# A change to a kernel

A Trainium2 kernel in raw Bass. Each change is traced through the code before it is run; then its result is given, and at the end why.

## The inputs

From the reference program:

~~~python
D_MODEL = 1024
BATCH = 1
SEQ = 512
DEPTH = 1
N_META = 16
BLOCK_Q = 128
EPS = 1e-6
NEG_INF = -1e30
SSM_WIDTH = D_MODEL // 2
SSM_GROUP = 16
SSM_GROUPS = SSM_WIDTH // SSM_GROUP
SSM_STATE = 64
DT_MIN = 1e-3
DT_MAX = 1e-1
ATT_HEADS = 4
QK_DIM = 64
V_DIM = 2 * QK_DIM
ATT_WIDTH = ATT_HEADS * V_DIM
QK_COLS = ATT_HEADS * 2 * QK_DIM
IN_COLS = SSM_WIDTH + 2 * QK_COLS + ATT_WIDTH + 2 * D_MODEL
SPLITS = (SSM_WIDTH,
          SSM_WIDTH + QK_COLS,
          SSM_WIDTH + 2 * QK_COLS,
          SSM_WIDTH + 2 * QK_COLS + ATT_WIDTH,
          SSM_WIDTH + 2 * QK_COLS + ATT_WIDTH + D_MODEL)
D_FF = ((8 * D_MODEL // 3 + 127) // 128) * 128
CONV_W = 3
DEPTH_2 = 2
CHUNK = 64
D_MIX = D_MODEL
GROUP_W = D_MIX // 4
NORM_EPS = 1e-6
MASK_VALUE = -1e30
GATE_FLOOR = 1e-20
A_KERNEL = 31
B_HEADS = 4
B_DK = GROUP_W // B_HEADS
B_DV = GROUP_W // B_HEADS
C_HEADS = 4
C_HEADDIM = GROUP_W // C_HEADS
C_GROUPS = 2
C_STATE = 128
C_CONV = 4
D_HEADS = 4
D_Q_RANK = 256
def setup_inputs(seed=0):
    out = dict(first_inputs(seed))
    for name, value in second_inputs(seed + 1).items():
        if name != "x":
            out[name + "_2"] = value
    return out
def setup_inputs(seed=0):
    import zlib
    import numpy as np
    out = dict(_drawn_inputs(seed))
    spreads = {}
    factors = {'ssm_a_re': 8.0,
     'ssm_a_im': 2.803,
     'ssm_log_dt': 2.808,
     'ssm_b_re': 3.942,
     'ssm_b_im': 3.935,
     'ssm_c_re': 3.981,
     'ssm_c_im': 3.941,
     'ssm_glu_b': 8.0,
     'q_norm_g': 4.218,
     'k_norm_g': 4.335,
     'subln_g': 3.981,
     'conv_b': 6.959,
     'post_norm_g_2': 3.042,
     'a_dw_b_2': 4.817,
     'a_ln_g_2': 8.0,
     'a_ln_b_2': 8.0,
     'a_pw_b_2': 5.95,
     'b_norm_g_2': 6.365,
     'c_norm_g_2': 3.848,
     'd_qa_g_2': 8.0,
     'd_kva_g_2': 8.0}
    for name, (base, spread) in spreads.items():
        noise = np.random.default_rng([zlib.crc32(name.encode()), seed]).standard_normal(out[name].shape)
        drawn = base * np.exp(spread * noise) if base else spread * noise
        out[name] = jnp.asarray(drawn.astype(out[name].dtype))
    for name, factor in factors.items():
        out[name] = (out[name] * factor).astype(out[name].dtype)
    return out
~~~

## The kernel

This version passes the check below. Parts that the changes do not touch are left out, as marked.

~~~python
from contextlib import ExitStack
import numpy as np
import concourse.bass as bass
from concourse import mybir
F32 = mybir.dt.float32
I32 = mybir.dt.int32
ACT = mybir.ActivationFunctionType
ALU = mybir.AluOpType
AX = mybir.AxisListType
P = 128
D = 1024
KD = D // P
NMETA = 16
SEQ = 512
T = SEQ + NMETA
H = T // 2
WSLOTS = 4
EPS = 1e-6
NFF = 22
FF0 = 12 + 4 + 16 + 2 + 8 + 8
# ... lines 21 to 34 left out
VEC2 = [("pre", 8), ("post", 8), ("dww", 2 * (TAPS + 1)), ("dwb", 2), ("lng", 2), ("lnb", 2), ("pwb", 2), ("lbl", 4),
        ("bng", 2), ("ccw", 24), ("ccb", 6), ("dtb", 1), ("alog", 1), ("dsk", 2), ("cng", 2), ("qag", 2), ("kvg", 1), ("isl", 1)]
CONSTS = [("ident", P), ("ones", P), ("pair64", P), ("mult", 28), ("lvl", 256), ("dist", T), ("mlamask", SEQ), ("causal", P),
# ... lines 38 to 47 left out
PHASE1 = ["u0", "u1", "u2", "u3", "q0", "q1", "nq0", "q2", "nq1", "q3", "nq2", "k0", "nq3", "tr0", "tr1", "tr2", "tr3",
# ... lines 49 to 56 left out
SWQ, SWR, SWK, SWV, SWP = 0, 768, 1024, 1280, 1536
WO = 4
UP1 = WO + NFF
def product_order():
    order = [(0, x) for x in (0, 3, 1, 2, 4, 5, 6)] + [(1, x) for x in range(7)]
    order += [(i, x) for i in (2, 3) for x in (0, 1, 2, 5, 6)] + [(2, 3), ("n", 0), (2, 4), (3, 3), (3, 4)]
    order += [(4, 0), (5, 0), ("n", 1), (4, 1), (5, 1)] + [(i, x) for i in (4, 5) for x in (4, 3, 2, 5, 6)]
    return order + [(i, x) for i in range(6, UP1 + 4) for x in range(7)]
def numbered(keys):
# ... lines 66 to 75 stand in the diff
    def __call__(self, name, add=1):
        self.base[name] = self.base.get(name, 0) + add
        return self.now(name)
    def now(self, name):
        return self.sems[name], self.base.get(name, 0)
def build(nc, a, out):
    with ExitStack() as ctx:
        def sb(name, shape, dt=F32):
            return ctx.enter_context(nc.sbuf_tensor(name, shape, dt))
        SEMS = {}
# ... lines 86 to 89 left out
        for b in range(8):
            sem(f"ba{b}")
# ... lines 92 to 100 left out
        for k in range(WSLOTS):
            sem(f"w_ready{k}")
            sem(f"w_free{k}")
        for name in ("par_in", "cst_in", "sc_far", "g_full", "ones_in", "eps_ready", "v_zero", "v_ready", "v_part", "o_turned", "v_fold", "s5_dt", "ys_gelu",
                     "out_done", "dve_step", "act_step", "pool_step", "sq_ready", "rms_root", "hn_ready", "s5_x", "s5_ph",
# ... lines 106 to 113 left out
        ring = sb("ring", [P, WSLOTS, 1024])
        X = sb("X", [P, KD, T])
        HN = sb("HN", [P, KD, T])
        R = sb("R", [P, T])
# ... lines 118 to 122 left out
        def c(name, lo=0, n=None, rows=P):
            s, e = CC[name]
            return cst[0:rows, s + lo:e if n is None else s + lo + n]
# ... lines 126 to 147 left out
        SS = cut(2 * 4 * (NB4 + 1), 2, 4, NB4 + 1)
# ... lines 149 to 151 left out
        COS = sb("COS", [P, SEQ])
        SIN = sb("SIN", [P, SEQ])
# ... lines 154 to 175 left out
        epsc = sb("epsc", [P, 4])
# ... lines 177 to 187 left out
        SA = cut(2 * 4 * 512, 2, 4, 512)
# ... lines 189 to 191 left out
        UU = cut(2 * 257, 2, 257)
# ... lines 193 to 195 left out
        UW = cut(4 * 257, 4, 257)
# ... lines 197 to 201 left out
        KH = NFF // 2
# ... lines 203 to 213 left out
        XK = X[:, :, NMETA:T]
        SW = V[:].rearrange("p a b -> p (a b)")[:, 0:NSW]
        PAR2 = V[:].rearrange("p a b -> p (a b)")[:, NSW:NSW + LAYERS * NV2].rearrange("p (l c) -> p l c", l=LAYERS)
        def v2(l, name, k=0, m=1, rows=P):
            s_ = V2[name][0] + k
            return PAR2[0:rows, l, s_:s_ + m]
# ... lines 220 to 272 left out
        HF = [slice(0, 256), slice(256, 512)]
        def bank(b):
            return PS[b // 2][:, b % 2, :]
# ... lines 276 to 283 left out
        def _(sp):
            n = Tally("sp", sp, SEMS)
            head = 3 * P + 28
            sp.dma_start(cst[:, 0:head], a["cst"][:, 0:head]).then_inc(SEMS["ones_in"], 16)
# ... lines 288 to 291 left out
            def load(k):
                if k >= WSLOTS:
                    sp.wait_ge(*n(f"w_free{k % WSLOTS}"))
                sp.dma_start(ring[:, k % WSLOTS, :], w[k]).then_inc(SEMS[f"w_ready{k % WSLOTS}"], 16)
# ... lines 296 to 300 left out
            sp.dma_start(cst[:, head:], a["cst"][:, head:]).then_inc(SEMS["cst_in"], 16)
# ... lines 302 to 309 left out
            for h, q in enumerate(HF):
                for t in range(KD):
                    sp.wait_ge(SEMS["x2"], (LAYERS - 1) * 2 * KD + h * KD + t + 1)
                    sp.dma_start(out[t][:, q], XK[:, t, q]).then_inc(SEMS["out_done"], 16)
            sp.wait_ge(SEMS["out_done"], 2 * 16 * KD)
        @block.tensor
        def _(pe):
# ... lines 317 to 320 left out
            def put(p, counted=True):
                pe.wait_ge(*n.now(f"free{p}"))
                if counted:
                    n.base[f"free{p}"] = n.base.get(f"free{p}", 0) + 1
            def slot(k):
                pe.wait_ge(*n(f"w_ready{k}", 16))
            def freed(ins, k):
                ins.then_inc(SEMS[f"w_free{k}"], 1)
            def norm_sum():
                put(0, False)
                for k in (0, 1, 2, 3, KD - 1):
                    if k < 4:
                        pe.wait_ge(*n("sq_ready"))
                    else:
                        pe.wait_ge(*n("sq_sum"))
# ... lines 336 to 420 left out
            over = {(0, 1): 3, (4, 1): 0, (4, 2): 1, (KD - 1, 2): 2}
# ... lines 422 to 452 left out
            def gate_half(k, h):
                if h == 0:
                    slot(k % 4)
                pe.wait_ge(*n.now(f"g_free{h}"))
# ... lines 457 to 534 left out
            for h in range(2):
                pe.wait_ge(*n.now(f"g_free{h}"))
# ... lines 537 to 578 left out
            def bank_free(at):
# ... lines 580 to 588 left out
                elif old[1] in (0, 3):
                    pe.wait_ge(SEMS["snap"], KEPT[old])
                else:
                    pe.wait_ge(SEMS["ff_u"], READ[old])
            half = [slice(14 + 257 * h, 271 + 257 * h) for h in range(2)]
            def product(i, x):
                at = AT[i, x]
                k = FF0 + 2 * (i - WO)
                sa, sv, s_ = k % WSLOTS, (k + 1) % WSLOTS, SA[:, i % 2]
                left = (ring[:, sa, 0:512], ring[:, sa, 512:1024], s_[:, 1], s_[:, 0], s_[:, 3], s_[:, 2], ring[:, sv, 512:1024])[x]
                rows = PJ[:, 12:20, :] if i < WO else HN[:, :, :]
                lo, hi = ([rows[:, r:r + 4, q] for q in half] for r in (0, 4))
# ... lines 601 to 610 left out
                over = []
                if at == 0:
                    over = [(FF0 - 2 * WO - 1) % WSLOTS]
                elif ORDER[at - 1][1] == 6:
                    k0 = FF0 + 2 * (ORDER[at - 1][0] - WO)
                    over = [(k0 + 1) % WSLOTS, k0 % WSLOTS]
                bank_free(at)
                for b in range(4):
                    if i == WO and x in (0, 1, 4):
                        pe.wait_ge(SEMS["hn_ready"], hn0 + {0: 1, 1: 5, 4: 9}[x] + b)
                    ins = mm(PS[at % 8 // 2][:, at % 2, 0:257], left[:, b * P:b * P + P], right[:, b, :], start=(b == 0), stop=(b == 3))
                    if over:
                        freed(ins, over.pop(0))
                ins.then_inc(SEMS["ff_p"], 1)
            def half_sum(h):
                at = AT["n", h]
                bank_free(at)
                pe.wait_ge(*n("sq_sum"))
                pe.wait_ge(SEMS["sq_ready"], n.base["sq_ready"] - (4 if h == 0 else 0))
                for k in range(6 - h, KD):
                    ins = mm(PS[at % 8 // 2][:, at % 2, 0:257], c("ones"), HN[:, k, half[h]], start=(k == 6 - h), stop=(k == KD - 1))
# ... lines 632 to 643 left out
            product(3, 4)
            product(4, 0)
            product(5, 0)
            half_sum(1)
            product(4, 1)
            product(5, 1)
            for i in (4, 5):
                for x in (4, 3, 2, 5, 6):
                    product(i, x)
# ... lines 653 to 669 stand in the diff
                            if steps[q][0] != m:
                                continue
                            b, w0 = steps[q][1], q * P
                            left = (ring[:, sa, w0:w0 + P], ring[:, sa, 512 + w0:512 + w0 + P], SA[:, j % 2, 1, w0:w0 + P],
                                    SA[:, j % 2, 0, w0:w0 + P], SA[:, j % 2, 3, w0:w0 + P], SA[:, j % 2, 2, w0:w0 + P],
                                    ring[:, sv, 512 + w0:512 + w0 + P])[x]
                            right = (hid[:, b, 0:256], hid[:, KH + b, 0:256], hid_t(1, b, 1)[:, 0], hid_t(0, b, 1)[:, 0],
                                     hid[:, KH + b, 256:512], hid_t(2, b, 1)[:, 0], hid_t(3, b, 1)[:, 0])[x]
                            at = AT[UP1 + m, x]
                            if b == 0:
                                bank_free(at)
                            ins = mm(PS[at % 8 // 2][:, at % 2, 0:256], left, right, start=(b == 0), stop=(b == KH - 1))
                            if b == KH - 1:
# ... lines 683 to 690 stand in the diff
                    pe.wait_ge(s, uses)
# ... lines 692 to 708 stand in the diff
                        slot(r)
                        take(b)
                    for i in range(lo, hi):
                        if j == 0:
                            chunk_in(i)
                        ins = mm(bank(b), ring[:, r, i * P:i * P + P], HN[:, i, 0:SEQ], start=(i == 0), stop=(i == KD - 1))
                        if i == 0 or (i == 1 and j == 0 and l == 0):
                            freed(ins, (r - 1 - i) % WSLOTS)
                    if hi == KD:
                        ins.then_inc(SEMS[f"ba{b}"], 1)
                def half(i):
                    part(10 + i // 2, 4 * (i % 2), 4 * (i % 2) + 4)
                def d_sums():
                    pe.wait_ge(*n("d_tok"))
                    take(2)
                    for b in range(2):
                        ins = mm(bank(2), c("ones"), SQD[:, b, :], start=(b == 0), stop=(b == 1))
                    ins.then_inc(SEMS["ba2"], 1)
                    take(3)
                    mm(bank(3), c("ones"), SQD[:, 2, :], start=True, stop=True).then_inc(SEMS["ba3"], 1)
                def d_query(h):
                    x = (6, 7, 2, 3)[h]
                    take(x)
# ... lines 732 to 734 left out
                    ins.then_inc(SEMS[f"ba{x}"], 1)
                def d_swapped():
                    take(5)
# ... lines 738 to 740 left out
                def d_keys(g):
                    for x in range(2):
                        take(4 + 2 * g + x)
                    for x in range(2):
                        b, hk = 4 + 2 * g + x, SWK + (2 * g + x) * 64
                        mm(bank(b)[64 * x:64 * x + 64], SW[:, hk:hk + 64], CK, start=True, stop=True).then_inc(SEMS[f"ba{b}"], 1)
                def d_values():
                    for x in range(2):
# ... lines 749 to 752 left out
                        ins.then_inc(SEMS[f"ba{2 + x}"], 1)
# ... lines 754 to 784 left out
                def b_level(i):
# ... lines 786 to 788 left out
                    for x in range(8):
                        cc, t = x // 4, x % 4
                        for hh in range(2):
# ... lines 792 to 795 left out
                            if x == 7:
                                ins.then_inc(SEMS[f"bd{6 + hh}" if i < 4 else f"ba{6 + hh}"], 1)
                def b_values():
                    pe.wait_ge(*n("b_tok"))
                    for x in range(2):
# ... lines 801 to 804 left out
                        ins.then_inc(SEMS[f"ba{6 + x}"], 1)
                def b_keys():
                    pe.wait_ge(*n("b_mul"))
                    for x in range(2):
# ... lines 809 to 812 left out
                        ins.then_inc(SEMS[f"ba{6 + x}"], 1)
# ... lines 814 to 841 left out
                def b_sums():
                    pe.wait_ge(*n("b_tok"))
                    for cc in range(2):
                        take(4 + cc)
                        mm(bank(4 + cc), c("pair64"), SQB[:, cc, :], start=True, stop=True).then_inc(SEMS[f"ba{4 + cc}"], 1)
# ... lines 847 to 866 left out
                def c_decay():
                    pe.wait_ge(*n("c_mul"))
                    for h in range(4):
                        take(2 + h)
                        mm(bank(2 + h), c("sel4", h * P, P, 4), AC4[0:4, :], start=True, stop=True).then_inc(SEMS[f"ba{2 + h}"], 1)
# ... lines 872 to 892 left out
                def c_states():
                    pe.wait_ge(*n("c_mul"))
                    pe.wait_ge(*n("c_tok"))
                    for x in range(2):
                        take(2 + x)
# ... lines 898 to 902 left out
                def c_out():
                    pe.wait_ge(*n("c_mul", 2))
                    pe.wait_ge(*n("c_cme"))
                    take(6)
                    take(7)
                    for e in range(2):
                        pair = [(g, 2 * g + (g + e) % 2, slice(64 * ((g + e) % 2), 64 * ((g + e) % 2) + 64)) for g in range(2)]
                        for t in range(4):
                            ts_ = slice(t * P, t * P + P)
                            for g, h, rows in pair:
                                ins = mm(bank(6 + g)[rows, ts_], XDT[:, t, h, :], DD[:, h, ts_], start=True, stop=(t == 0))
                            if t == 0:
                                continue
                            for g, h, rows in pair:
                                ins = mm(bank(6 + g)[rows, ts_], HS[:, t - 1, h * 64:h * 64 + 64], EAB[:, h, ts_], start=False, stop=True)
                                if t == 3 and e:
                                    ins.then_inc(SEMS[f"bd{6 + g}"], 1)
                def c_sums():
                    pe.wait_ge(*n("c_tok"))
# ... lines 922 to 933 stand in the diff
                pe.wait_ge(*n("small_in", 16))
                pe.wait_ge(*n("d_mul"))
                d_swapped()
                d_query(0)
                d_query(1)
                part(6)
                d_query(2)
                d_query(3)
                part(7)
# ... lines 943 to 945 left out
                part(8)
                part(9)
                pe.wait_ge(*n("d_tok"))
                pe.wait_ge(*n("d_q"))
                s, uses = n.now("bf4")
# ... lines 951 to 1028 left out
                for i in range(4):
                    j = NPROJ + i
                    slot(j % WSLOTS)
                    take(j % 2)
                    for x, src in enumerate((24, 25, 26, 27, 20, 21, 22, 23)):
# ... lines 1034 to 1036 left out
                        ins = mm(bank(j % 2), ring[:, j % WSLOTS, b * P:b * P + P], PJ2[:, src, :], start=(x == 0), stop=(x == KD - 1))
                        if x == 0:
                            freed(ins, (j - 1) % WSLOTS)
                    ins.then_inc(SEMS[f"ba{j % 2}"], 1)
                def tail(i, h, lo=0, hi=KD):
                    j = NPROJ + i
                    if lo == 0:
                        if h == 0:
                            slot(j % WSLOTS)
                        take(j % 2)
                    for x, src in enumerate((24, 25, 26, 27, 20, 21, 22, 23)):
                        if not lo <= x < hi:
                            continue
                        b = src - 20
# ... lines 1051 to 1069 stand in the diff
                def post_sum(h):
                    take(2)
                    pe.wait_ge(*n("y_sum"))
                    mm(bank(2)[:, 0:256], c("ones"), PJ2[:, KD - 2, HF[h]], start=True, stop=False)
                    pe.wait_ge(*n("y_sq", KD if h == 0 else 4))
                    mm(bank(2)[:, 0:256], c("ones"), PJ2[:, KD - 1, HF[h]], start=False, stop=True).then_inc(SEMS["ba2"], 1)
                def pre_sum(h):
                    take(3)
                    for k in range(KD):
                        pe.wait_ge(*n("sq_ready"))
                        ins = mm(bank(3)[:, 0:256], c("ones"), HN[:, k, HF[h]], start=(k == 0), stop=(k == KD - 1))
                    ins.then_inc(SEMS["ba3"], 1)
# ... lines 1082 to 1091 left out
                if l + 1 < LAYERS:
                    head(0, 0, 0, 4)
                    post_sum(1)
                    head(0, 0, 4, KD)
                    head(1, 0)
                    head(2, 0)
                    pre_sum(1)
                    head(3, 0)
# ... lines 1100 to 1102 left out
        def _(act):
            n = Tally("act", act, SEMS)
            af = nc.scalar.activation
            def step(ins):
                ins.then_inc(SEMS["act_step"], 1)
                act.wait_ge(*n("act_step"))
            def mark(name):
                act.drain().then_inc(SEMS[name], 1)
            act.wait_ge(SEMS["eps_ready"], 1)
            def log_exp():
                nc.scalar.preload_act_table_set("natural_log_exp_and_others")
            def norm(src, ready, nb=2, width=H):
                log_exp()
                for k in range(KD):
                    ready(k)
                    af(HN[:, k, 0:nb * width], src[:, k, :], ACT.Square).then_inc(SEMS["sq_ready"], 1)
                root(nb, width)
            def root(nb=2, width=H):
                act.wait_ge(*n("act_full0"))
                step(af(R[:, 0:nb * width].rearrange("p (a b) -> p a b", a=nb), PS[0][:, 0:nb, 0:width], ACT.Ln,
                        bias=epsc[:, 0:1], scale=1.0 / D))
                af(R[:, 0:nb * width], R[:, 0:nb * width], ACT.Exp, scale=-0.5).then_inc(SEMS["rms_root"], 1)
            log_exp()
            act.wait_ge(SEMS["par_in"], 16)
            af(s5c[:, 0, :], par1[:, V1["ldt"][0]:V1["ldt"][1]], ACT.Exp).then_inc(SEMS["s5_dt"], 1)
            for k in range(KD):
                act.wait_ge(SEMS[f"x_in{k}"], 16)
                af(HN[:, k, :], X[:, k, :], ACT.Square).then_inc(SEMS["sq_ready"], 1)
# ... lines 1131 to 1136 left out
            step(act.drain())
# ... lines 1138 to 1145 left out
            def square(dst):
                step(act.drain())
                af(R[:, :], PJ[:, dst, :], ACT.Square).then_inc(SEMS["qk_sq"], 1)
            def sqroot(name, j):
                p = BANK[name]
                act.wait_ge(*n(f"act_full{p}"))
                af(two(RT[:, j, :]), halves(p), ACT.Ln, bias=epsc[:, 0:1], scale=1.0 / 64).then_inc(SEMS[f"free{p}"], 1)
                step(act.drain())
                af(RT[:, j, :], RT[:, j, :], ACT.Exp, scale=-0.5).then_inc(SEMS["qk_root"], 1)
# ... lines 1155 to 1165 left out
            step(act.drain())
# ... lines 1167 to 1235 left out
            for k in range(2):
                act.wait_ge(*n(f"act_full{k}"))
                af(two(PJ[:, 12 + k, :]), halves(k), ACT.Tanh, scale=0.5).then_inc(SEMS[f"free{k}"], 1)
            act.wait_ge(*n("qk_n"))
            step(act.drain())
            af(PJ[:, 0:4, :], PJ[:, 0:4, :], ACT.Gelu_apprx_tanh).then_inc(SEMS["ys_gelu"], 1)
            def gate(k, h):
                act.wait_ge(*n("g_full"))
                af(PJ[:, 12 + k, h * H:h * H + H], PS[h][:, 1, 0:H], ACT.Tanh, scale=0.5).then_inc(SEMS[f"g_free{h}"], 1)
# ... lines 1245 to 1258 left out
            def weighed(h, t):
# ... lines 1260 to 1263 left out
                af(OR[0:rows, h * 5 + t, :], PS[1][0:rows, 0, 0:P], ACT.Copy, scale=rs).then_inc(SEMS["free1"], 1)
# ... lines 1265 to 1298 left out
            step(act.drain())
            step(af(st[:, OS:OS + 5 * HEADS], st[:, OS:OS + 5 * HEADS], ACT.Ln, bias=epsc[:, 0:1], scale=1.0 / P))
            af(st[:, OS:OS + 5 * HEADS], st[:, OS:OS + 5 * HEADS], ACT.Exp, scale=-0.5).then_inc(SEMS["o_root"], 1)
            gate(15, 1)
            for m in range(4):
                act.wait_ge(*n(f"act_full{m}"))
                af(two(TH[:, m, :]), halves(m), ACT.Tanh, scale=0.5, bias=glub2[:, m:m + 1]).then_inc(SEMS["glu_th"], 1)
            for h in range(HEADS):
                act.wait_ge(*n(f"act_full{h}"))
                af(PJ[:, h + 4, 0:NMETA], ps(h)[:, 0:NMETA], ACT.Copy, scale=lamc[:, 6:7])
                af(PJ[:, h + 4, NMETA:T], ps(h)[:, P:P + SEQ], ACT.Copy, scale=lamc[:, 6:7]).then_inc(SEMS[f"free{h}"], 1)
# ... lines 1310 to 1312 left out
            def square(k, q):
                act.wait_ge(*n("h_ready"))
                af(HN[:, k, q], X[:, k, q], ACT.Square).then_inc(SEMS["sq_ready"], 1)
            def half_rms(h):
                b, q = AT["n", h] % 8, half[h]
                act.wait_ge(*n("act_full0"))
                af(R[:, q], PS[b // 2][:, b % 2, 0:257], ACT.Ln, bias=epsc[:, 0:1], scale=1.0 / D).then_inc(SEMS["n_read"], 1)
                step(act.drain())
                af(R[:, q], R[:, q], ACT.Exp, scale=-0.5).then_inc(SEMS["rms_root"], 1)
# ... lines 1322 to 1324 left out
            def kept(i, x):
                at = AT[i, x]
                act.wait_ge(SEMS["ff_p"], DONE[i, x])
                af(SN[:, i % 2, x // 3], PS[at % 8 // 2][:, at % 2, 0:257], ACT.Copy, scale=0.5 if i < WO else 1.0)\
                    .then_inc(SEMS["snap"], 1)
# ... lines 1330 to 1340 left out
            kept(3, 0)
# ... lines 1342 to 1344 left out
            kept(2, 3)
# ... lines 1346 to 1348 left out
            kept(3, 3)
            square(7, half[1])
            square(6, half[1])
            kept(4, 0)
            kept(5, 0)
            half_rms(1)
            nc.scalar.preload_act_table_set("gelu_apprx_tanh_and_others")
            kept(4, 3)
            gelu()
            kept(5, 3)
            for i in range(6, UP1):
                kept(i, 0)
                gelu()
                kept(i, 3)
            gelu()
            act.wait_ge(*n("d_trig_arg"))
            af(COS[:, :], COS[:, :], ACT.Sin)
            af(SIN[:, :], SIN[:, :], ACT.Sin).then_inc(SEMS["d_trig"], 1)
            kept(UP1, 0)
            kept(UP1, 3)
            def full(b):
                act.wait_ge(*n(f"ba{b}"))
# ... lines 1371 to 1389 stand in the diff
                def head(j, q, w=256):
                    full(j % 2)
                    o = bank(j % 2)[:, 0:w]
                    if j < 3:
                        af(SQD[:, j, q], o, ACT.Square)
                        released(af(PJ2[:, (18, 19, 17)[j], q], o, ACT.Copy), j % 2)
                    else:
                        af(PJ2[:, 16, q], o, ACT.Copy)
                        released(af(KRR[rr, q], o[96:128], ACT.Copy), 1)
                def evac_gate(j, dst, x):
                    full(j % 2)
                    af(GT[x // 2][:, x % 2, :], bank(j % 2), ACT.Tanh, scale=0.5)
                    released(af(PJ2[:, dst, :], bank(j % 2), ACT.Copy), j % 2)
                def swapped():
                    full(5)
                    for h in range(HEADS):
                        ins = af(QR[rr, h, :], bank(5)[32 * h:32 * h + 32], ACT.Copy, scale=-(QKR ** -0.5))
                    released(ins, 5)
                def query(h):
                    x = (6, 7, 2, 3)[h]
                    full(x)
                    released(af(QF[0:QKR, h, :], bank(x)[0:QKR], ACT.Copy, scale=-(QKR ** -0.5)), x)
                    mark("d_qe")
                def d_exps(t):
                    act.wait_ge(*n("d_sc"))
                    x = SD[:, t, 0:t * P + P]
                    af(x, x, ACT.Exp, bias=sd[:, t:t + 1], scale=-1.0, accum_out=sd[:, 4 + t:5 + t])
# ... lines 1417 to 1421 left out
                def b_rect(i):
                    m = 1 << i
                    act.wait_ge(SEMS["b_zero"], 1)
                    full(6)
                    full(7)
                    for b in range(P // (2 * m)):
                        r0 = 2 * m * b
                        ins = af(BS[r0:r0 + m, :, :, r0 + m:r0 + 2 * m],
                                 PS[3][r0:r0 + m].rearrange("p h (x q) -> p h x q", x=8)[:, :, :, m * b:m * b + m], ACT.Copy)
                    released(ins, 6)
                    mark("bf7")
                    mark("b_act")
# ... lines 1434 to 1444 stand in the diff
                full(2)
                released(af(RD[:, 0, :], bank(2), ACT.Ln, bias=epsc[:, 0:1], scale=1.0 / 256), 2)
                full(3)
                released(af(RD[:, 1, :], bank(3), ACT.Ln, bias=epsc[:, 0:1], scale=1.0 / P), 3)
                step(act.drain())
                af(RD[:, :, :], RD[:, :, :], ACT.Exp, scale=-0.5).then_inc(SEMS["d_root"], 1)
                evac(4, 6)
                evac(5, 8, ACT.Tanh)
                mark("a_act")
                act.wait_ge(*n("c_dve"))
                step(af(R[0:4, 0:SEQ], R[0:4, 0:SEQ], ACT.Exp, scale=-1.0))
                af(LB2[0:4, 0:1], v2(l, "alog", rows=4), ACT.Exp)
                af(R[0:4, 0:SEQ], R[0:4, 0:SEQ], ACT.Ln, bias=epsc[0:4, 2:3]).then_inc(SEMS["c_act"], 1)
# ... lines 1458 to 1461 left out
                af(LB[:, 4:6], LB[:, 4:6], ACT.Tanh, scale=0.5).then_inc(SEMS["b_act"], 1)
# ... lines 1463 to 1467 left out
                for g in range(2):
                    for x in range(2):
                        b = 4 + 2 * g + x
                        full(b)
                        released(af(KF[0:64, 2 * g + x, :], bank(b)[64 * x:64 * x + 64], ACT.Copy), b)
                for x in range(2):
                    full(2 + x)
                    released(af(VD[:, 2 * x:2 * x + 2, :].rearrange("p a b -> p (a b)"), bank(2 + x), ACT.Copy), 2 + x)
# ... lines 1476 to 1481 left out
                for h in range(HEADS):
# ... lines 1483 to 1493 left out
                    if h == 2:
                        act.wait_ge(*n("a_dve"))
                        af(SQA[:, :, :], CA[:, :, :], ACT.Square).then_inc(SEMS["a_sq"], 1)
# ... lines 1497 to 1509 left out
                    if h == 2:
# ... lines 1511 to 1513 left out
                        step(act.drain())
                        af(RA, RA, ACT.Exp, scale=-0.5).then_inc(SEMS["a_act"], 1)
# ... lines 1516 to 1536 left out
                    if h == 2:
                        c_tanh(1)
                        act.wait_ge(*n("a_dve"))
                        af(SQA[:, :, :], CA[:, :, :], ACT.Tanh, scale=0.5).then_inc(SEMS["a_act"], 1)
# ... lines 1541 to 1563 left out
                af(WCOL[:, :, :], WCOL[:, :, :], ACT.Exp).then_inc(SEMS["c_act"], 1)
# ... lines 1565 to 1567 left out
                af(DD[:, :, :], DD[:, :, :], ACT.Exp).then_inc(SEMS["c_act"], 1)
                act.wait_ge(*n("b_dve"))
                af(SQB[:, :, :], ACC[:, :, :], ACT.Square).then_inc(SEMS["b_tok"], 1)
# ... lines 1571 to 1576 left out
                step(act.drain())
                af(RB[:, :, :], RB[:, :, :], ACT.Exp, scale=-0.5).then_inc(SEMS["b_act"], 1)
# ... lines 1579 to 1584 left out
                af(SQC[:, :, :], YC[:, :, :], ACT.Square).then_inc(SEMS["c_tok"], 1)
# ... lines 1586 to 1588 left out
                step(act.drain())
                af(RC[:, :, :], RC[:, :, :], ACT.Exp, scale=-0.5).then_inc(SEMS["c_act"], 1)
# ... lines 1591 to 1593 left out
                def evac_y(i, q, w=256):
                    full(i % 2)
                    af(PJ2[:, i, q], bank(i % 2)[:, 0:w], ACT.Square).then_inc(SEMS["y_sq"], 1)
                    released(af(HNY[:, i, q], bank(i % 2)[:, 0:w], ACT.Copy), i % 2)
                def half_root(b, q):
                    full(b)
                    released(af(R[:, q], bank(b)[:, 0:256], ACT.Ln, bias=epsc[:, 0:1], scale=1.0 / D), b)
                    step(act.drain())
                    af(R[:, q], R[:, q], ACT.Exp, scale=-0.5).then_inc(SEMS["rms_root"], 1)
                def squares(k0, q):
                    for k in range(k0, k0 + 4):
                        act.wait_ge(*n("x2"))
                        af(HN[:, k, q], XK[:, k, q], ACT.Square).then_inc(SEMS["sq_ready"], 1)
# ... lines 1607 to 1632 left out
        def _(pool):
            n = Tally("pool", pool, SEMS)
            tt = nc.gpsimd.tensor_tensor
            def step(ins):
                ins.then_inc(SEMS["pool_step"], 1)
                pool.wait_ge(*n("pool_step"))
# ... lines 1639 to 1670 left out
            for l in range(LAYERS):
                if l == 0:
                    pool.wait_ge(SEMS["o_norm"], 1)
                    pool.dma_start(PAR2[:, :, :], a["par2"]).then_inc(SEMS["par2_in"], 16)
# ... lines 1675 to 1698 left out
        def _(dve):
# ... lines 1700 to 1702 left out
            def link(ins):
                ins.then_inc(SEMS["dve_step"], 1)
                dve.wait_ge(*n("dve_step"))
            def mark(name):
                dve.drain().then_inc(SEMS[name], 1)
            def post(name):
                dve.sem_inc(SEMS[name], 1)
            def join():
                link(dve.drain())
# ... lines 1712 to 1717 left out
            def norm(x, gain, width, t0=0):
                dve.wait_ge(*n("rms_root"))
                for k in range(KD):
                    stt(HN[:, k, 0:width], x[:, k, :], gain(k), R[:, 0:width], ALU.mult, ALU.mult).then_inc(SEMS["hn_ready"], 1)
# ... lines 1722 to 1753 left out
            for k in range(5, KD):
                dve.wait_ge(SEMS["sq_ready"], k + 1)
# ... lines 1756 to 1760 left out
            sa, ca, ka = SIN[:, 0:448], COS[:, 0:448], T2[:, 0, 0:448]
# ... lines 1762 to 1820 left out
            for a_ in range(4):
# ... lines 1822 to 1825 left out
                s0, s1 = (SS[:, r, :, 1:NB4 + 1] for r in range(2))
# ... lines 1827 to 1908 left out
            def sums(i):
                k = FF0 + 2 * (i - WO)
                sa, sv = k % WSLOTS, (k + 1) % WSLOTS
                for k_ in (k, k + 1):
                    dve.wait_ge(SEMS[f"w_ready{k_ % WSLOTS}"], 16 * (k_ // WSLOTS + 1))
                a11, a12 = ring[:, sa, 0:512], ring[:, sa, 512:1024]
                a21, a22 = ring[:, sv, 0:512], ring[:, sv, 512:1024]
                s1, s2, s3, s4 = (SA[:, i % 2, x] for x in range(4))
# ... lines 1917 to 1949 left out
            def part(i, x, w=257):
                at = AT[i, x]
                dve.wait_ge(SEMS["ff_p"], DONE[i, x])
                return PS[at % 8 // 2][:, at % 2, 0:w]
            def kept(i, x, w=257):
                dve.wait_ge(SEMS["snap"], KEPT[i, x])
                return SN[:, i % 2, x // 3, 0:w]
            def kept_sums(i):
                return UW[:, 2 * (i % 2)], UW[:, 2 * (i % 2) + 1]
            def out_first(i):
                x0, (u2, _) = X[:, 2 * i, half[0]], kept_sums(i)
                s1 = kept(i, 0)
                link(tt(x0, x0, s1, ALU.add))
                stt(x0, part(i, 1), 0.5, x0, ALU.mult, ALU.add).then_inc(SEMS["ff_u"], 1)
                if i > 1:
                    mark("h_ready")
                stt(u2, part(i, 2), 0.5, s1, ALU.mult, ALU.add).then_inc(SEMS["ff_u"], 1)
                join()
            def out_over(i):
# ... lines 1969 to 1971 left out
                stt(x0, part(i, 4), 0.5, x0, ALU.mult, ALU.add).then_inc(SEMS["ff_u"], 1)
                mark("h_ready")
            def out_lower(i):
                x1, (u2, u3) = X[:, 2 * i + 1, half[0]], kept_sums(i)
                stt(u3, part(i, 5), 0.5, u2, ALU.mult, ALU.add).then_inc(SEMS["ff_u"], 1)
                join()
                link(tt(x1, x1, u3, ALU.add))
                stt(x1, part(i, 6), 0.5, x1, ALU.mult, ALU.add).then_inc(SEMS["ff_u"], 1)
# ... lines 1980 to 1986 left out
            def squares_added(k, q, value):
                dve.wait_ge(SEMS["sq_ready"], KD + value)
                link(tt(HN[:, k, q], HN[:, k, q], HN[:, k - 1, q], ALU.add))
            def half_norm2(h, k0):
                for k in range(k0, k0 + 4):
                    stt(HN[:, k, half[h]], X[:, k, half[h]], v1("g2", k), R[:, half[h]], ALU.mult, ALU.mult)\
                        .then_inc(SEMS["hn_ready"], 1)
# ... lines 1994 to 2019 left out
            dve.wait_ge(*n("rms_root"))
# ... lines 2021 to 2028 left out
            dve.wait_ge(*n("rms_root"))
# ... lines 2030 to 2047 left out
            lo, hi = quarters(HN[:, :, :])
# ... lines 2049 to 2052 left out
            for j in range(NFF):
# ... lines 2054 to 2056 left out
                s1, u2, u3 = kept(i, 0), UU[:, 0], UU[:, 1]
                tt(FA[:, 0:257], s1, part(i, 1), ALU.add).then_inc(SEMS["ff_u"], 1)
                tt(u2, s1, part(i, 2), ALU.add).then_inc(SEMS["ff_u"], 1)
                join()
                s5 = kept(i, 3)
                link(tt(u3, u2, s5, ALU.add))
                tt(FA[:, 257:514], u3, part(i, 4), ALU.add).then_inc(SEMS["ff_u"], 1)
# ... lines 2064 to 2070 left out
                tt(u3, u2, part(i, 5), ALU.add).then_inc(SEMS["ff_u"], 1)
                join()
                link(tt(BV[:, 255:512], u3, s5, ALU.add))
                tt(BV[:, 0:255], u3[:, 2:257], part(i, 6)[:, 2:257], ALU.add).then_inc(SEMS["ff_u"], 1)
# ... lines 2075 to 2095 left out
            post("d_trig_arg")
            dve.wait_ge(*n("d_trig"))
            link(ts(SIN[:, :], SIN[:, :], c("sgn"), None, ALU.mult))
            def total(m):
                i = UP1 + m
                u2, u3 = UU[:, 0, 0:256], UU[:, 1, 0:256]
                x0, x1 = X[:, 2 * m, NMETA:T], X[:, 2 * m + 1, NMETA:T]
                s1 = kept(i, 0, 256)
                link(tt(x0[:, 0:256], x0[:, 0:256], s1, ALU.add))
                tt(x0[:, 0:256], x0[:, 0:256], part(i, 1, 256), ALU.add).then_inc(SEMS["ff_u"], 1)
                tt(u2, s1, part(i, 2, 256), ALU.add).then_inc(SEMS["ff_u"], 1)
                join()
                s5 = kept(i, 3, 256)
                link(tt(u3, u2, s5, ALU.add))
                link(tt(x0[:, 256:512], x0[:, 256:512], u3, ALU.add))
                tt(x0[:, 256:512], x0[:, 256:512], part(i, 4, 256), ALU.add).then_inc(SEMS["ff_u"], 1)
                mark("x1_ready")
                tt(u3, u2, part(i, 5, 256), ALU.add).then_inc(SEMS["ff_u"], 1)
                link(tt(x1[:, 256:512], x1[:, 256:512], s5, ALU.add))
                tt(x1[:, 0:256], x1[:, 0:256], u3, ALU.add)
                link(tt(x1[:, 256:512], x1[:, 256:512], u3, ALU.add))
                tt(x1[:, 0:256], x1[:, 0:256], part(i, 6, 256), ALU.add).then_inc(SEMS["ff_u"], 1)
# ... lines 2118 to 2142 stand in the diff
                ts(CWH[:, 24:30], v2(l, "ccb", 0, 6), 0.5, None, ALU.mult)
                v.memset(HP[:, :, 0:30], 0.0)
                dve.wait_ge(*n("d_misc"))
                link(ts(DT4, PJ2[0:4, 16, :], v2(l, "dtb", rows=4), None, ALU.add))
                stt(R[0:4, 0:SEQ], DT4, -1.0, DT4, ALU.mult, ALU.max).then_inc(SEMS["c_dve"], 1)
                dve.wait_ge(*n("d_root"))
                for b in range(2):
                    stt(CQ[:, b, :], CQ[:, b, :], v2(l, "qag", b), RD[:, 0, :], ALU.mult, ALU.mult)
                stt(CK, CK, v2(l, "kvg"), RD[:, 1, :], ALU.mult, ALU.mult).then_inc(SEMS["d_mul"], 1)
                dve.wait_ge(*n("c_act"))
                link(stt(DT4, DT4, 0.0, R[0:4, 0:SEQ], ALU.max, ALU.add))
# ... lines 2154 to 2156 left out
                def taps(cc, lo, hi):
                    for tap in range(lo, hi):
                        x, w1 = HP[:, cc, tap:tap + SEQ], DWH[:, 32 * cc + tap:32 * cc + tap + 1]
                        if tap == 0:
                            link(ts(CA[:, cc, :], x, w1, v2(l, "dwb", cc), ALU.mult, ALU.add))
# ... lines 2162 to 2166 left out
                def scores(t):
                    w_ = t * P + P
                    got(2 + t % 2)
                    released(v.tensor_tensor_reduce(SD[:, t, 0:w_], bank(2 + t % 2)[:, 0:w_], c("mlamask", SEQ - w_, w_), 1.0, 3.0e38,
# ... lines 2171 to 2279 left out
                def xs(m):
# ... lines 2281 to 2450 left out
                def residual(q):
                    dve.wait_ge(*n("rms_root"))
                    for k in range(KD):
                        link(stt(PJ2[:, 8 + k, q], HNY[:, k, q], v2(l, "post", k), R[:, q], ALU.mult, ALU.mult))
                        tt(XK[:, k, q], XK[:, k, q], PJ2[:, 8 + k, q], ALU.add).then_inc(SEMS["x2"], 1)
                def half_norm(q):
                    dve.wait_ge(*n("rms_root"))
                    for k in range(KD):
                        stt(HN[:, k, q], XK[:, k, q], v2(l + 1, "pre", k), R[:, q], ALU.mult, ALU.mult).then_inc(SEMS["hn_ready"], 1)
# ... lines 2460 to 2486 left out
def layout(x):
# ... lines 2488 to 2502 left out
    down = f["w_down"][0].reshape(2, NFF // 2, P, 4, 2, P).transpose(3, 1, 4, 2, 0, 5).reshape(NFF // 2, 4, 2, P, 2, P)
# ... lines 2504 to 2601 left out
~~~

## The check

Each version is built for the chip and then run in the instruction-level simulator with its race detector on. The run must end, and the outputs must be finite and agree with the reference within bounds. A version can fail by a data race, a semaphore race, a deadlock, NaN or inf, wrong values, a read of memory that it has not written, or a refusal by the build. The simulator fills memory that was never written with NaN and refuses most reads of bytes that still belong to an earlier tile.

## Change 1, to the kernel above

~~~diff
--- before.py
+++ after.py
@@ -66,10 +66,11 @@
     return {key: k + 1 for k, key in enumerate(keys)}
 ORDER = product_order()
 AT = {key: k for k, key in enumerate(ORDER)}
-DONE = numbered(key for key in ORDER if key[0] != "n")
+LAST = UP1 + 3
+DONE = numbered([key for key in ORDER if key[0] not in ("n", LAST)] + [(LAST, x) for x in (0, 1, 2, 5, 6, 3, 4)])
 KEPT = numbered(key for key in ORDER if key[0] != "n" and key[1] in (0, 3))
 READ = numbered([(i, x) for i in (0, 1) for x in (1, 2, 4, 5, 6)] + [(i, x) for i in (2, 3) for x in (1, 2, 5, 6)]
-                + [(2, 4), (3, 4)] + [(i, x) for i in range(4, UP1 + 4) for x in (1, 2, 4, 5, 6)])
+                + [(2, 4), (3, 4)] + [(i, x) for i in range(4, LAST) for x in (1, 2, 4, 5, 6)] + [(LAST, x) for x in (1, 2, 5, 6, 4)])
 class Tally:
     def __init__(self, who, eng, sems):
         self.who, self.eng, self.sems, self.base = who, eng, sems, {}
@@ -653,17 +654,20 @@
             for i in range(6, UP1):
                 for x in range(7):
                     product(i, x)
-            for g in range(KH):
+            def down(g, xs):
                 j = NFF + g
                 sa, sv = (FF0 + 2 * j) % WSLOTS, (FF0 + 2 * j + 1) % WSLOTS
-                slot(sa)
-                slot(sv)
+                if xs[0] == 0:
+                    slot(sa)
+                    slot(sv)
                 if g < 3:
                     pe.wait_ge(*n("dt_ready"))
                 steps = [divmod(4 * g + q, KH) for q in range(4)]
-                over = [(sa - 1) % WSLOTS, (sa - 2) % WSLOTS]
+                over = [(sa - 1) % WSLOTS, (sa - 2) % WSLOTS] if xs[0] == 0 else []
+                if xs == (3,) and g == KH - 2:
+                    over = [(FF0 + 2 * (NFF + KH) - 1 - y) % WSLOTS for y in range(2)]
                 for m in sorted({m for m, _ in steps}):
-                    for x in range(7):
+                    for x in xs:
                         if x == 2 and m == steps[0][0]:
                             pe.wait_ge(*n("sa_ready"))
                         for q in range(4):
@@ -683,8 +687,10 @@
                                 ins.then_inc(SEMS["ff_p"], 1)
                             elif over:
                                 freed(ins, over.pop(0))
-            pe.wait_ge(SEMS["ff_u"], len(READ))
-            pe.wait_ge(SEMS["snap"], len(KEPT))
+            for g in range(KH - 2):
+                down(g, tuple(range(7)))
+            for g in (KH - 2, KH - 1):
+                down(g, (0, 1, 2, 5, 6))
             def take(b):
                 s, uses = n.now(f"bf{b}")
                 if uses:
@@ -692,17 +698,6 @@
                 n(f"bf{b}")
             turned = [0]
             for l in range(LAYERS):
-                if l == 0:
-                    take(0)
-                    for k in range(5, KD):
-                        if k == 5:
-                            pe.wait_ge(*n("sq_sum"))
-                            n("sq_ready", 6)
-                        else:
-                            pe.wait_ge(*n("sq_ready"))
-                        ins = mm(bank(0), c("ones"), HN[:, k, 0:SEQ], start=(k == 5), stop=(k == KD - 1))
-                    ins.then_inc(SEMS["ba0"], 1)
-                    n("hn_ready", KD)
                 def part(j, lo=0, hi=KD):
                     r, b = j % WSLOTS, j % 2
                     if lo == 0:
@@ -922,12 +917,43 @@
                     for g in range(2):
                         take(4 + g)
                         mm(bank(4 + g), c("ones"), SQC[:, g, :], start=True, stop=True).then_inc(SEMS[f"ba{4 + g}"], 1)
+                def head(j, h, lo=0, hi=KD):
+                    if lo == 0:
+                        if h == 0:
+                            slot(j)
+                        take(j % 2)
+                    for x in range(lo, hi):
+                        if j == 0:
+                            pe.wait_ge(*n("hn_ready"))
+                        ins = mm(bank(j % 2)[:, 0:256], ring[:, j, x * P:x * P + P], HN[:, x, HF[h]], start=(x == 0), stop=(x == KD - 1))
+                        if x == 0 and (j == 0) == (h == 0) and (j or l):
+                            freed(ins, (j - 1) % WSLOTS)
+                    if hi == KD:
+                        ins.then_inc(SEMS[f"ba{j % 2}"], 1)
+                def first_sum(h):
+                    take(3)
+                    pe.wait_ge(*n("sq_sum") if h == 0 else n.now("sq_sum"))
+                    for k in range(5, KD):
+                        if k > 5:
+                            pe.wait_ge(SEMS["sq_ready"], n.base["sq_ready"] + 8 + 2 * h)
+                        ins = mm(bank(3)[:, 0:256], c("ones"), HN[:, k, HF[h]], start=(k == 5), stop=(k == KD - 1))
+                    ins.then_inc(SEMS["ba3"], 1)
                 if l == 0:
-                    for j in range(4):
-                        part(j)
-                else:
-                    for j in range(4):
-                        head(j, 1)
+                    for g in (KH - 2, KH - 1):
+                        down(g, (3,))
+                    pe.wait_ge(SEMS["ff_u"], READ[LAST, 6])
+                    first_sum(0)
+                    for g in (KH - 2, KH - 1):
+                        down(g, (4,))
+                    pe.wait_ge(SEMS["snap"], len(KEPT))
+                    head(0, 0)
+                    first_sum(1)
+                    n("sq_ready", 10)
+                    pe.wait_ge(SEMS["ff_u"], len(READ))
+                    for j in (1, 2, 3):
+                        head(j, 0)
+                for j in range(4):
+                    head(j, 1)
                 d_sums()
                 part(4)
                 part(5)
@@ -1051,19 +1077,6 @@
                         ins = mm(bank(j % 2)[:, 0:256], ring[:, j % WSLOTS, b * P:b * P + P], PJ2[:, src, HF[h]],
                                  start=(x == 0), stop=(x == KD - 1))
                         if x == 0 and (i == 4) == (h == 0):
-                            freed(ins, (j - 1) % WSLOTS)
-                    if hi == KD:
-                        ins.then_inc(SEMS[f"ba{j % 2}"], 1)
-                def head(j, h, lo=0, hi=KD):
-                    if lo == 0:
-                        if h == 0:
-                            slot(j)
-                        take(j % 2)
-                    for x in range(lo, hi):
-                        if j == 0:
-                            pe.wait_ge(*n("hn_ready"))
-                        ins = mm(bank(j % 2)[:, 0:256], ring[:, j, x * P:x * P + P], HN[:, x, HF[h]], start=(x == 0), stop=(x == KD - 1))
-                        if x == 0 and (j == 0) == (h == 0):
                             freed(ins, (j - 1) % WSLOTS)
                     if hi == KD:
                         ins.then_inc(SEMS[f"ba{j % 2}"], 1)
@@ -1371,19 +1384,6 @@
             def released(ins, b):
                 ins.then_inc(SEMS[f"bf{b}"], 1)
             for l in range(LAYERS):
-                if l == 0:
-                    log_exp()
-                    for k in range(KD):
-                        if k % 2 == 0 and k:
-                            kept(UP1 + k // 2, 0)
-                            kept(UP1 + k // 2, 3)
-                        act.wait_ge(SEMS["x1_ready"], k + 1)
-                        af(HN[:, k, 0:SEQ], XK[:, k, :], ACT.Square).then_inc(SEMS["sq_ready"], 1)
-                    full(0)
-                    ins = af(R[:, 0:SEQ], bank(0), ACT.Ln, bias=epsc[:, 0:1], scale=1.0 / D)
-                    released(ins, 0)
-                    step(act.drain())
-                    af(R[:, 0:SEQ], R[:, 0:SEQ], ACT.Exp, scale=-0.5).then_inc(SEMS["rms_root"], 1)
                 def evac(j, dst, func=ACT.Copy):
                     full(j % 2)
                     released(af(PJ2[:, dst, :], bank(j % 2), func, scale=1.0 if func == ACT.Copy else 0.5), j % 2)
@@ -1434,11 +1434,34 @@
                 def c_tanh(m):
                     act.wait_ge(*n("c_dve"))
                     af(PJ2[:, 10 + m, :], CX[:, m % 3, :], ACT.Tanh).then_inc(SEMS["c_th"], 1)
+                def first_square(k, q):
+                    act.wait_ge(*n("x1_ready"))
+                    af(HN[:, k, q], XK[:, k, q], ACT.Square).then_inc(SEMS["sq_ready"], 1)
+                def first_root(q):
+                    full(3)
+                    released(af(R[:, q], bank(3)[:, 0:256], ACT.Ln, bias=epsc[:, 0:1], scale=1.0 / D), 3)
+                    step(act.drain())
+                    af(R[:, q], R[:, q], ACT.Exp, scale=-0.5).then_inc(SEMS["rms_root"], 1)
+                if l == 0:
+                    log_exp()
+                    for k in range(6):
+                        if k % 2 == 0 and k:
+                            kept(UP1 + k // 2, 0)
+                            kept(UP1 + k // 2, 3)
+                        first_square(k, slice(0, SEQ))
+                    kept(LAST, 0)
+                    first_square(6, HF[0])
+                    first_square(7, HF[0])
+                    kept(LAST, 3)
+                    first_root(HF[0])
+                    first_square(7, HF[1])
+                    first_square(6, HF[1])
+                    head(0, HF[0])
+                    first_root(HF[1])
+                    for j in (1, 2, 3):
+                        head(j, HF[0])
                 for j in range(4):
-                    if l == 0:
-                        head(j, slice(0, SEQ), SEQ)
-                    else:
-                        head(j, HF[1])
+                    head(j, HF[1])
                     if j == 2:
                         mark("d_tok")
                 mark("d_misc")
@@ -2118,25 +2141,48 @@
                 mark("x1_ready")
             n.base["sq_ready"] = KD + 12
             sums(UP1 + 2)
-            for m in range(4):
+            for m in range(3):
                 total(m)
                 for g in range(3 * m + 3, min(3 * m + 6, KH)):
                     sums(UP1 + g)
-                if m == 3:
-                    break
                 for k in range(2 * m, 2 * m + 2):
                     dve.wait_ge(*n("sq_ready"))
                     if k:
                         link(tt(HN[:, k, 0:SEQ], HN[:, k, 0:SEQ], HN[:, k - 1, 0:SEQ], ALU.add))
             post("sq_sum")
+            def first_norm(q):
+                dve.wait_ge(*n("rms_root"))
+                for k in range(KD):
+                    stt(HN[:, k, q], XK[:, k, q], v2(0, "pre", k), R[:, q], ALU.mult, ALU.mult).then_inc(SEMS["hn_ready"], 1)
+            u2, u3, u4 = UU[:, 0, 0:256], UU[:, 1, 0:256], UW[:, 0, 0:256]
+            x0, x1 = XK[:, 6, :], XK[:, 7, :]
+            s1 = kept(LAST, 0, 256)
+            link(tt(x0[:, HF[0]], x0[:, HF[0]], s1, ALU.add))
+            tt(x0[:, HF[0]], x0[:, HF[0]], part(LAST, 1, 256), ALU.add).then_inc(SEMS["ff_u"], 1)
+            mark("x1_ready")
+            tt(u2, s1, part(LAST, 2, 256), ALU.add).then_inc(SEMS["ff_u"], 1)
+            join()
+            tt(u3, u2, part(LAST, 5, 256), ALU.add).then_inc(SEMS["ff_u"], 1)
+            join()
+            link(tt(x1[:, HF[0]], x1[:, HF[0]], u3, ALU.add))
+            tt(x1[:, HF[0]], x1[:, HF[0]], part(LAST, 6, 256), ALU.add).then_inc(SEMS["ff_u"], 1)
+            mark("x1_ready")
+            s5 = kept(LAST, 3, 256)
+            tt(u4, u2, s5, ALU.add)
+            link(tt(u3, u3, s5, ALU.add))
+            link(tt(x1[:, HF[1]], x1[:, HF[1]], u3, ALU.add))
+            post("x1_ready")
+            link(tt(x0[:, HF[1]], x0[:, HF[1]], u4, ALU.add))
+            dve.wait_ge(SEMS["par2_in"], 16)
+            first_norm(HF[0])
+            tt(x0[:, HF[1]], x0[:, HF[1]], part(LAST, 4, 256), ALU.add).then_inc(SEMS["ff_u"], 1)
+            mark("x1_ready")
+            first_norm(HF[1])
             def got(b):
                 dve.wait_ge(*n(f"bd{b}"))
             def released(ins, b):
                 ins.then_inc(SEMS[f"bf{b}"], 1)
-            dve.wait_ge(SEMS["par2_in"], 16)
             for l in range(LAYERS):
-                if l == 0:
-                    norm(XK, lambda k: v2(l, "pre", k), SEQ)
                 tt(LB[:, 4:6], v2(l, "lbl", 2, 2), v2(l, "lbl", 0, 2), ALU.subtract).then_inc(SEMS["b_dve"], 1)
                 ts(DWH[:, :], v2(l, "dww", 0, 64), 0.5, None, ALU.mult)
                 ts(CWH[:, 0:24], v2(l, "ccw", 0, 24), 0.5, None, ALU.mult)
~~~

### Trace

1. The diff in order:
   - Tables: `LAST = UP1 + 3`. `DONE` and `READ` are renumbered for `LAST` only.
   - PE: the down loop becomes `down(g, xs)`, with new `over` lists for `w_free`. The final two groups run x = 0,1,2,5,6 first.
   - PE: the waits on `ff_u` and `snap` totals move. The layer-0 sum on bank 0 goes.
   - PE: `head` moves up and its `freed` condition gains `and (j or l)`. `first_sum` uses bank 3. Layer 0 uses eight half heads in place of four `part` calls.
   - ACT: the full-width squares and root are replaced by `first_square`, `first_root` and half heads, touching HN, R and `x1_ready`.
   - DVE: `total(3)` is unrolled in the new order with `u4` in UW. `first_norm` replaces `norm(XK, ...)`.

2. Banks of `LAST`. `ORDER` has 44 entries before i=6, so `AT[29,0]` = 44+7*23 = 205, bank 5. The x values 0..6 sit in banks 5,6,7,0,1,2,3. Does `first_sum(0)` on bank 3 overwrite (LAST,6)? It follows `pe.wait_ge(SEMS["ff_u"], READ[LAST, 6])`. DVE counts parts 1, 2, 5, 6 and then 4, as `READ` has it. `head(0, 0)` on bank 0 follows `snap >= len(KEPT)`, after ACT's `kept(LAST, 3)`. `head(1, 0)` on bank 1 follows `ff_u >= len(READ)`. All three are closed.

3. `ff_p` order. KH=11. Group 8 covers blocks 32..35: m=2, b=10, then m=3, b=0..2 for all seven x. Group 9 is b=3..6 and group 10 is b=7..10. The counts for `LAST` come only in group 10, in the order 0,1,2,5,6, then 3, then 4. `DONE` agrees. `bank_free` runs only in group 8, at b=0, for `LAST`.

4. Operands of the delayed products. x=3 and x=4 take `SA[:, j % 2, 0, ...]` and `SA[:, j % 2, 3, ...]`, with no ring bytes. Group 9 has j=31, half 1; group 10 has j=32, half 0. The last `sums` calls are groups 9 and 10, so nothing overwrites either half. Their `sa_ready` waits happened at x=2. `sums(UP1+10)` reuses group 8's half only after `w_ready` of slots 2 and 3, and those loads need the frees that group 9's first matmuls give.

5. `w_free` around the end of the down product. FF0=50. Group 9 sits in slots 112%4=0 and 1; group 10 in 2 and 3. `down(9, (0,...))` frees 3 and 2, holding group 8. `down(10, (0,...))` frees 1 and 0. `down(9, (3,))` has `over` = 115%4=3 and 114%4=2, freed on b=3 and b=4. By then all ring reads of group 10 have been issued on PE, whose matmuls complete in program order according to the Trainium skill's TensorE page, and DVE's read is covered by `sa_ready`. These two frees replace those of `part(0)` at i=0 and i=1. The first `head(0, 0)` must therefore free nothing, which is what `(j or l)` provides. Then `head(1,1)`, `head(2,1)`, `head(3,1)` free 0, 1, 2 and `part(4)` frees 3. Layer 0's start balances.

6. `sq_ready` counts from 20. Chunks 0..5 give 26, (6,HF0) 27, (7,HF0) 28, (7,HF1) 29, (6,HF1) 30. `first_sum(0)` waits base+8=28 and `first_sum(1)` base+10=30; then `n("sq_ready", 10)` sets 30. DVE waits only 21..26. These match. `x1_ready` rises to 6 over three totals, then 7, 8, 9, 10 in the order of ACT's four last squares.

7. `hn_ready`: the old block advanced the PE tally by 8 for one norm of 8. Now two halves give 16, and `head(0,0)` and `head(0,1)` each wait eight steps. The body of `chunk_in` is left out, but it no longer takes part here. Bank tallies: bank 3 gains two takes and two releases by `first_root`. Banks 0 and 1 have four head takes each, and ACT's eight heads release four each.

8. DVE arithmetic. x0 first half gains s1 + p1. x1 first half gains u2 + p5 + p6. x1 second half gains u2 + p5 + s5. x0 second half gains u2 + s5 + p4. `total` gives the same sums, except that the order of addition differs slightly. `u2` and `u3` are joined before use, and `u4` is read after links. The HF[0] norm overwrites squares already summed, since `rms_root` follows `ba3`. The first norm needs x=3-side work and `first_sum(0)` but not x=4, so no cycle forms: PE goes on with x=4 and `head(0, 0)`, while DVE then adds p4.

9. Where else is `head` called? The unchanged end of the layer body has:
   `if l + 1 < LAYERS:` / `head(0, 0, 0, 4)` / `post_sum(1)` / `head(0, 0, 4, KD)` / `head(1, 0)` ...
   This runs inside iteration l of the same loop and computes the next layer's first product. `head` reads `l` at call time. At the boundary of the first and second layers l is still 0. Does `if x == 0 and (j == 0) == (h == 0) and (j or l):` still free there? With j=0, h=0, x=0, the first two terms are true and `0 or 0` is 0. Nothing is freed. The removed version of `head` freed `(0 - 1) % 4` = slot 3 at this call.

10. Does another line free slot 3 there? `tail` frees `(j-1) % WSLOTS` for each of its weights, so the layer's last weight is left to the next `head(0, 0)`. `head` indexes the ring by plain j, so the next layer starts at slot 0 and that last weight sits in slot 3. The later `head(0, 0, 4, KD)` never reaches x=0. `head(1, 0)` and `head(2, 0)` have j≠0 with h=0 and free nothing. No printed free of slot 3 comes before the next layer's `part(4)`.

11. Following the shortfall: SP loads the next layer's weight 3 after `sp.wait_ge(*n(f"w_free{k % WSLOTS}"))` for slot 3, whose count is now one too low. That load is never issued. PE reaches `head(3, 0)`, does `slot(3)` and waits for a `w_ready3` that needs it. The missing free would first come from PE's own `part(4)`, behind this wait. ACT and DVE then wait for PE. `DEPTH_2 = 2` and `v2(l + 1, "pre", k)` show that this boundary exists.

12. Weighing: the reordered down product, the bank hand-offs and the tallies close in the printed lines. The missing free of slot 3 at the end of layer 0 is certain on every schedule, because it depends on a Python value at build time. No printed race precedes it. The forecast is a hang between the two layers, with SP waiting on `w_free3` and PE on `w_ready3`.

Verdict before the run: it deadlocks (chance of passing: 4 in 100).

### Result

The version deadlocked.

~~~text
DeadlockException: Deadlock detected!
simulate(): machine quiescent with 37 timeline(s) still parked — deadlock:
  core 0 I-381: parked on SemWait { wait: SyncWait { sync_type: semaphore, id: 148, ant_name: Some("w_free3"), wait_mode: sem_ge_imm, wait_value: Some(39), wait_reg: None }, receive_overhead_ns: 0 }
  core 0 I-4283: parked on SemWait { wait: SyncWait { sync_type: semaphore, id: 147, ant_name: Some("w_ready3"), wait_mode: sem_ge_imm, wait_value: Some(624), wait_reg: None }, receive_overhead_ns: 12 }
  core 0 I-6438: parked on SemWait { wait: SyncWait { sync_type: semaphore, id: 102, ant_name: Some("ba1"), wait_mode: sem_ge_imm, wait_value: Some(24), wait_reg: None }, receive_overhead_ns: 8 }
  core 0 I-6893: parked on SemWait { wait: SyncWait { sync_type: semaphore, id: 233, ant_name: Some("d_misc"), wait_mode: sem_ge_imm, wait_value: Some(2), wait_reg: None }, receive_overhead_ns: 35 }
[cut]
~~~

## Trying a fix

Steps 9 to 11 found it. SP's `w_free3` wait, 39, lacks the skipped free; PE's `w_ready3` wait, 624 = 39*16, needs the unissued load; ACT's `ba1` 24 and `d_misc` 2 follow. The printed guard pairs load 39 with 38 frees, so a left-out line likely adds one. The message is cut.

~~~diff
--- before.py
+++ after.py
@@ -927,5 +927,5 @@
                             pe.wait_ge(*n("hn_ready"))
                         ins = mm(bank(j % 2)[:, 0:256], ring[:, j, x * P:x * P + P], HN[:, x, HF[h]], start=(x == 0), stop=(x == KD - 1))
-                        if x == 0 and (j == 0) == (h == 0) and (j or l):
+                        if x == 0 and (j == 0) == (h == 0) and (j or hi < KD):
                             freed(ins, (j - 1) % WSLOTS)
                     if hi == KD:
~~~

The opening `head(0, 0)` has `hi == KD` and still frees nothing; `head(0, 0, 0, 4)` frees slot 3 once at its first matmul. The calls with j above 0 keep their frees, so each slot again gets one free per load. The risk is a race or wrong value in layer 1 that the hang hid, or a tally resting on left-out lines. Layer 0 ran through, which makes a pass likely. Chance of passing: 88 in 100.

The patched version passed the check.

The pass confirms that the boundary free was missing and that the hang hid no second fault the check catches; the patched version was not run on a chip. The patch cures the fault and keeps the change's order of work, but ties the opening call to `hi == KD`. Crediting slot 3 there instead of in `down(g, (3,))` is another place. "Layer 0 ran through" overstates: PE stopped in that iteration's closing `head` calls. The added one in SP's wait value was a guess at left-out lines.

## Why change 1 failed

The rule comes from the code's `load`: each load after the first four waits for one more `w_free` increment of its slot, so every use of a slot that is loaded again owes one free. Before the change, `part(0)` opened layer 0 and gave its own frees, while `head` served the layer boundary and the openings of later layers, and its `head(0, 0, 0, 4)` freed slot 3 without a test on `l`. A chip would likely hang too, since the increment is absent from the program; not run.

The trace in hindsight. Steps 9 to 11 decided it, and the parked semaphores agree with them. Recounted: `AT` 205 and bank 5, group blocks 32..35, slots 112%4=0 and 115%4=3, and `x1_ready` 7 to 10 all hold. Step 10's placing of the last weight in slot 3 rested on a left-out `NPROJ` and on head's plain `j` index; the message supports it. The pass of the patched version supports the closings of the reordered down product and bank hand-offs in the simulator.

To carry over. When the condition on a helper's slot release changes, evaluate it at every call site with the values its variables hold there, including a call at the end of one layer that works for the next while `l` still holds the old value, and count each slot's frees against the waits of its loads.
